# A change to a kernel

A Trainium2 kernel in raw Bass. Each change is traced through the code before it is run; then its result is given, and at the end why.

## The inputs

From the reference program:

~~~python
D_MODEL = 1024
BATCH = 1
SEQ = 512
DEPTH = 1
D_MIX = D_MODEL
N_DN_HEADS = 4
DN_HEAD_DIM = 128
D_DN = N_DN_HEADS * DN_HEAD_DIM
CONV_K = 4
CHUNK = 64
POOL_WINDOWS = (2, 4, 8, 16)
N_POOL_GROUPS = len(POOL_WINDOWS)
D_POOL = D_MIX - D_DN
POOL_GROUP_DIM = D_POOL // N_POOL_GROUPS
D_IN_PROJ = 4 * D_DN + 2 * N_DN_HEADS + D_POOL
SPLITS = (3 * D_DN, 4 * D_DN, 4 * D_DN + N_DN_HEADS, 4 * D_DN + 2 * N_DN_HEADS)
N_EXPERTS = 32
TOP_K = 4
D_EXPERT = D_MODEL
SWIGLU_LIMIT = 7.0
SWIGLU_ALPHA = 1.702
MOE_BLOCK = 256
RMS_EPS = 1e-6
L2_EPS = 1e-6
kernel_name = 'hybrid_deltanet_pool_moe_block'
_drawn_inputs = setup_inputs
def setup_inputs(seed: int = 0) -> dict:
    key = jax.random.key(seed)
    ks = jax.random.split(key, 18)
    L = DEPTH
    f32 = jnp.float32
    def nrm(k, shape, scale):
        return jax.random.normal(k, shape, f32) * scale
    x = nrm(ks[0], (BATCH, SEQ, D_MODEL), 1.0)
    attn_norm_w = 1.0 + nrm(ks[1], (L, D_MODEL), 0.02)
    w_in = nrm(ks[2], (L, D_MODEL, D_IN_PROJ), D_MODEL ** -0.5)
    conv_w = nrm(ks[3], (L, CONV_K, 3 * D_DN), CONV_K ** -0.5)
    a_log = jnp.log(jax.random.uniform(ks[4], (L, N_DN_HEADS), f32, 1.0, 16.0))
    dt = jnp.exp(jax.random.uniform(ks[5], (L, N_DN_HEADS), f32, math.log(1e-3), math.log(1e-1)))
    dt_bias = dt + jnp.log(-jnp.expm1(-dt))
    dn_norm_w = 1.0 + nrm(ks[6], (L, DN_HEAD_DIM), 0.02)
    pool_w = nrm(ks[7], (L, N_POOL_GROUPS, POOL_GROUP_DIM, POOL_GROUP_DIM), POOL_GROUP_DIM ** -0.5)
    pool_scale = 1.0 + nrm(ks[8], (L, D_POOL), 0.1)
    w_out = nrm(ks[9], (L, D_MIX, D_MODEL), D_MIX ** -0.5)
    ffn_norm_w = 1.0 + nrm(ks[10], (L, D_MODEL), 0.02)
    w_router = nrm(ks[11], (L, D_MODEL, N_EXPERTS), D_MODEL ** -0.5)
    b_router = nrm(ks[12], (L, N_EXPERTS), 0.01)
    w_gate_up = nrm(ks[13], (L, N_EXPERTS, D_MODEL, 2 * D_EXPERT), D_MODEL ** -0.5)
    b_gate_up = nrm(ks[14], (L, N_EXPERTS, 2 * D_EXPERT), 0.01)
    w_down = nrm(ks[15], (L, N_EXPERTS, D_EXPERT, D_MODEL), D_EXPERT ** -0.5)
    b_down = nrm(ks[16], (L, N_EXPERTS, D_MODEL), 0.01)
    final_norm_w = 1.0 + nrm(ks[17], (D_MODEL,), 0.02)
    return {'x': x, 'attn_norm_w': attn_norm_w, 'w_in': w_in, 'conv_w': conv_w,
            'a_log': a_log, 'dt_bias': dt_bias, 'dn_norm_w': dn_norm_w,
            'pool_w': pool_w, 'pool_scale': pool_scale, 'w_out': w_out,
            'ffn_norm_w': ffn_norm_w, 'w_router': w_router, 'b_router': b_router,
            'w_gate_up': w_gate_up, 'b_gate_up': b_gate_up, 'w_down': w_down,
            'b_down': b_down, 'final_norm_w': final_norm_w}
def setup_inputs(seed=0):
    import zlib
    import numpy as np
    out = dict(_drawn_inputs(seed))
    spreads = {}
    factors = {'b_gate_up': 8.0, 'b_down': 8.0, 'final_norm_w': 2.871}
    for name, (base, spread) in spreads.items():
        noise = np.random.default_rng([zlib.crc32(name.encode()), seed]).standard_normal(out[name].shape)
        drawn = base * np.exp(spread * noise) if base else spread * noise
        out[name] = __import__('jax').numpy.asarray(drawn.astype(out[name].dtype))
    for name, factor in factors.items():
        out[name] = (out[name] * factor).astype(out[name].dtype)
    return out
~~~

## The kernel

This version passes the check below. Parts that the changes do not touch are left out, as marked.

~~~python
import math
from contextlib import ExitStack
import concourse.bass as bass
from concourse import mybir
F32, I32, U32, BF16 = mybir.dt.float32, mybir.dt.int32, mybir.dt.uint32, mybir.dt.bfloat16
ALU, ACT, AX = mybir.AluOpType, mybir.ActivationFunctionType, mybir.AxisListType
P = 128
D = 1024
T = 512
TB = T // P
KD = D // P
H = 4
CONV = 4
CH = 64
NCH = T // CH
# ... lines 16 to 19 left out
E, TOPK = 32, 4
SLOTS = 32
Q = P // SLOTS
QD = D // Q
MAXB = T * TOPK // SLOTS + E
# ... lines 25 to 27 left out
OOB = 4096.0
UNIT = 2 * D
NGU = KD
NU = KD + KD // 2
RING = 20
AHEAD = 4
EARLY = 2
def moe_block(nc, x, attn_norm_w, w_in, conv_w, a_log, dt_bias, dn_norm_w, pool_w, pool_scale, w_out,
              ffn_norm_w, w_router, b_router, w_gate_up, b_gate_up, w_down, b_down, final_norm_w,
              out, pair_rows, x1_rows):
    ctx = ExitStack()
    with ctx:
        def sb(name, shape, dt=F32):
            return ctx.enter_context(nc.sbuf_tensor(name, shape, dt))
        def sem(name):
            return ctx.enter_context(nc.semaphore(name))
        ring = sb("ring", [P, RING * UNIT])
        late = ring[:, EARLY * UNIT:]
# ... lines 46 to 55 left out
        qkv = room(0, NQKV, T)
        qs, ks, vs = qkv[:, 0:H], qkv[:, H:2 * H], qkv[:, 2 * H:]
        UU = room(2048, NC, P)
        WT = room(4096, NC, 2, CH)
        zs = room(6144, H, T)
        win = room(8192, 3, KD * 256).rearrange("p n (k c) -> p n k c", k=KD)
        h2 = room(8192, TB, D)
        junk = room(14400, D)
        GUM, NG, BI, AT, TM, YM = [room(14336 + 1024 * i, NC, CH) for i in range(6)]
        KKD, TRv = YM, YM
        sqq = room(20480, H, T)
        VTOK = room(20480, NC, P)
        wout = room(14336, KD, D)
        pbuf = room(22528, 4, PAD + T)
        KTOK = room(24640, NC, P)
        cbuf = [room(26688 + 512 * i, T) for i in range(2)]
        ba_part = room(27904, T)
        osq = room(27904, P)
        h2T = room(24576, KD, T)
        braw = ring[:, UNIT:UNIT + 768]
        bias_part = ring[:, UNIT + 768:UNIT + 1920].rearrange("p (n c) -> p n c", n=3)
        QKT = ring[:, UNIT:UNIT + 1024].rearrange("p (c f) -> p c f", c=NC)
        STs = ring[:, UNIT + 1024:UNIT + 1536].rearrange("p (a b d) -> p a b d", a=2, b=2)
        DIAG = ring[:, UNIT + 1536:2 * UNIT].rearrange("p (c f) -> p c f", c=4)
        X0, HOMES = 16, 18
        xs = ring[:, X0 * UNIT:HOMES * UNIT].rearrange("p (b d) -> p b d", b=TB)
        taken = [HOMES * UNIT]
        def early(*dims, dt=F32):
            n = math.prod(dims) // (2 if dt == BF16 else 1)
            v = ring[:, taken[0]:taken[0] + n]
            taken[0] += n
            assert taken[0] <= RING * UNIT
            v = v if dt == F32 else v.bitcast(dt)
            names = "abc"[:len(dims)]
            return v if len(dims) == 1 else v.rearrange(f"p ({' '.join(names)}) -> p {' '.join(names)}",
                                                        **dict(zip(names, dims)))
        hbuf = sb("hbuf", [P, KD * T])
        hT = hbuf[:, :].rearrange("p (k t) -> p k t", k=KD)
        cat = sb("cat", [P, KD * T])
        catT = cat[:, :].rearrange("p (k t) -> p k t", k=KD)
        xdiag = cat[:, 0:TB * P].rearrange("p (b i) -> p b i", b=TB)
        DX = cat[:, 0:1024].rearrange("p (c f) -> p c f", c=NC)
        TRk = DX
        TR = cat[:, 1024:2048].rearrange("p (c f) -> p c f", c=NC)
        lg_part = cat[:, 1536:2048]
        aux = sb("aux", [P, 2304])
# ... lines 102 to 106 left out
        h2p = [v.bitcast(BF16).rearrange("p (b d) -> p b d", b=TB) for v in (
            hbuf[:, 0:TB * D // 2], hbuf[:, TB * D // 2:], aux[:, 0:TB * D // 2])]
        cst = early(8, P)
        ident, ones, same, lowS, causal, later, first, second = [cst[:, i, :] for i in range(8)]
        E3 = sb("E3", [96, SLOTS], BF16)
        iotas = room(27712, 3, CH).bitcast(I32)
        iotaf = sb("iotaf", [P, T + SLOTS])
# ... lines 114 to 116 left out
        pcol = sb("pcol", [P, 61])
        NANW, NCV, NDN, NPS = 0, 8, 56, 57
        sm = sb("sm", [P, 48])
        epsc = sb("epsc", [P, 2])
# ... lines 121 to 130 left out
        bch = sb("bch", [P, 2, 2])
        bcr = sb("bcr", [P, 2 * H + E])
        shared = early(2 * (PAD + T))
        pool_t = shared[:, :].rearrange("p (a b) -> p a b", a=2)
        fnw = shared[:, 0:D]
        bias3 = cat[0:96, 0:3 * D // 2].bitcast(BF16)
# ... lines 137 to 140 left out
        tk = early(4, TB, TOPK)
        oh, ohw = [cat[:, a:a + 512].rearrange("p (b e k) -> p b e k", b=TB, e=E) for a in (2560, 3072)]
        maskf = cat[:, 3712:3840].rearrange("p (b e) -> p b e", b=TB)
        chn = cat[:, 3584:3712].rearrange("p (b e) -> p b e", b=TB)
        nbi = early(E, dt=I32)
# ... lines 146 to 149 left out
        rank = sb("rank", [P, TB, E])
        gi = early(TB, E, 2)
        tab = sb("tab", [1, 3 * E + 1 + 2 * P], I32)
        USED, VISIT = E + 1 + 2 * P, 2 * E + 1 + 2 * P
        key = cat[:, 2336:2400].rearrange("p (n e) -> p n e", n=2)
        kcol = early(4)
        pml = cat[:, 2048:2304].rearrange("p (n c) -> p n c", n=2)
        hot = cat[:, 1536:1792].bitcast(BF16).rearrange("p (b q s) -> p b q s", b=TB, q=Q)
        gip = sb("gip", [P, TB, E, 6], BF16)
        gie = sb("gie", [P, TB, 6], BF16)
        selu = sb("selu", [96, SLOTS], BF16)
        seld = sb("seld", [96, SLOTS], BF16)
        xgT = cat[:, 2304:2560]
        gc, sg, uc, act_, actT = [cat[:, a:a + 256].rearrange("p (n c) -> p n c", n=2)
# ... lines 164 to 170 stand in the diff
        def bank(b, a=None):
            v = ps[:, b, :]
            return v.rearrange("p (a b) -> p a b", a=a) if a else v
        def gu_bank(half):
            return (0, 3)[half]
        def quarter(v, q, half):
            return v.rearrange("p s (j r) -> p s j r", r=P)[:, :, 4 * half:4 * half + 4, SLOTS * q:SLOTS * (q + 1)]
        def bc(v, n, at):
            return v.unsqueeze(at).to_broadcast([*v.shape[:at], n, *v.shape[at:]])
        x_in = [sem(f"x_in{i}") for i in range(TB)]
        par_in, wba_in, bc_in, pool_router_in, fnw_in, wout_in, braw_in = [sem(n) for n in (
            "par_in", "wba_in", "bc_in", "pool_router_in", "fnw_in", "wout_in", "braw_in")]
        win_in = [sem(f"win_in{i}") for i in range(3)]
        slot_in = [sem(f"slot_in{i}") for i in range(RING)]
# ... lines 185 to 192 stand in the diff
            "gin_ok", "gexp_in", "gln_in", "g_ok", "gcum_ps", "gcs_ok", "gex_ok", "spread_ok")]
        prep_ps, ktok_ps, vtok_ps = [sem(n) for n in (
            "prep_ps", "ktok_ps", "vtok_ps")]
        dx_ok, dexp_ok, nk_ok, rt_ok, rr_ok, ktok_ok, tr0_ok, tm_ok = [sem(n) for n in (
            "dx_ok", "dexp_ok", "nk_ok", "rt_ok", "rr_ok", "ktok_ok", "tr0_ok", "tm_ok")]
        qkt_ok, sqq_ok, nq_ok, vtok_ok, y_ps, ym_ok, tr_ps, tr_ok, trkv_ok = [sem(n) for n in (
            "qkt_ok", "sqq_ok", "nq_ok", "vtok_ok", "y_ps", "ym_ok", "tr_ps", "tr_ok", "trkv_ok")]
        u_ps, u_ok, w_ps, w_ok, kdn_ok, ws_ps, vn_ok, su_ps, st_ok, o_ps, o_ok = [sem(n) for n in (
            "u_ps", "u_ok", "w_ps", "w_ok", "kdn_ok", "ws_ps", "vn_ok", "su_ps", "st_ok", "o_ps", "o_ok")]
        intra_ok, osq_ok, oms_ok, ort_ok, diag_ok, dtr_ps, cat_ok = [sem(n) for n in (
# ... lines 203 to 205 left out
        pool_ps, pooled_ok, op_ps, x1_ok, s2_ok, h2_ok, h2t_ps, h2t_lo, lg_ps = [sem(n) for n in (
            "pool_ps", "pooled_ok", "op_ps", "x1_ok", "s2_ok", "h2_ok", "h2t_ps", "h2t_lo", "lg_ps")]
        top_ok, texp_ok, mask_ok, rank_ps, ebc_ok, tab_ps, tab_ok = [sem(n) for n in (
            "top_ok", "texp_ok", "mask_ok", "rank_ps", "ebc_ok", "tab_ps", "tab_ok")]
        info_step, slot_ok, seld_ok, sel_step, hot_ok, gat_ps, idx_ps, gu_half, xgt_ok = [sem(n) for n in (
            "info_step", "slot_ok", "seld_ok", "sel_step", "hot_ok", "gat_ps", "idx_ps", "gu_half", "xgt_ok")]
        gub_used, w_used, gc_ok, uc_step, sg_ok, act_ok, actt_ok, dnb_used, ys_ok, scattered, rowi_ok = [sem(n) for n in (
            "gub_used", "w_used", "gc_ok", "uc_step", "sg_ok", "act_ok", "actt_ok", "dnb_used", "ys_ok",
            "scattered", "rowi_ok")]
        fin_sum, fin_sq, fin_rt, fin_o, stored, act_step = [sem(n) for n in (
# ... lines 216 to 222 stand in the diff
                n[0] += 1
                ins.then_inc(s, 1)
                eng.wait_ge(s, start + n[0])
            link.n = n
            return link
        def unit_src(e, u):
            if u < NGU:
                return w_gate_up[0, bass.ds(e, 1), u * P:(u + 1) * P, :].rearrange("a p c -> (a p) c")
            c = 2 * (u - NGU)
            return w_down[0, bass.ds(e, 1), c * P:(c + 2) * P, :].rearrange("a (c p) n -> p (a c) n", c=2)
        def unit_dst(slot, u):
            v = ring[:, slot * UNIT:(slot + 1) * UNIT]
            return v if u < NGU else v.rearrange("p (c n) -> p c n", c=2)
        def slot_of(j, u):
            return (NU * j + u) % RING, (NU * j + u) // RING
        block = ctx.enter_context(nc.Block())
# ... lines 239 to 245 stand in the diff
            return ps[:, b:b + 2, :].rearrange("p a (c f) -> p (a c) f", f=f)
        def group(a):
            return slice(NC // 2 * a, NC // 2 * (a + 1))
        def colb(v, n):
            return bc(v, n, 2)
        def mask(v, n):
            return bc(v, n, 1)
        @block.sync
        def _(sp):
            for b in range(TB):
                sp.dma_start(xs[:, b, :], x[0, b * P:(b + 1) * P, :]).then_inc(x_in[b], 16)
            w_in_v = w_in[0].rearrange("(k p) c -> p k c", p=P)
            pieces = (H * P, H * P + 256, 0, 256, 2 * H * P, 2 * H * P + 256, C_P, C_P + 256, C_Z, C_Z + 256)
            def load_piece(n):
                sp.dma_start(win[:, n % 3], w_in_v[:, :, bass.ds(pieces[n], 256)]).then_inc(win_in[n % 3], 16)
# ... lines 261 to 272 left out
                sp.dma_start(unit_dst(slot, u), unit_src(e, u)).then_inc(slot_in[slot], 16)
            load_unit(0, 0, 0)
            sp.wait_ge(proj_ps, 2)
            load_piece(3)
            sp.wait_ge(bias_ok, 1)
# ... lines 278 to 286 stand in the diff
            load_unit(0, 8, 8)
            sp.wait_ge(pool_mix, 4)
            sp.dma_start(fnw, ffn_norm_w.to_broadcast([P, D])).then_inc(fnw_in, 16)
            load_unit(1, 1, 13)
            sp.wait_ge(ws_ps, NCH - 1)
# ... lines 292 to 298 left out
            load_unit(0, 5, 5)
            sp.wait_ge(op_ps, 2 * TB)
            sp.wait_ge(bias_out, 6 * 16)
            sp.dma_start(cat[0:96, 0:1024], bias_rows[0].rearrange("(r c) -> r c", r=96)).then_inc(bias_home, 16)
            sp.dma_start(cat[0:96, 1024:1536], bias_rows[1].rearrange("(r c) -> r c", r=96)).then_inc(bias_home, 16)
# ... lines 304 to 309 stand in the diff
                load_unit(n // NU, n % NU, n)
            sp.wait_ge(h2p_ok, 3 * TB)
            for n in (6, 7):
                load_unit(n // NU, n % NU, n)
            sp.wait_ge(stored, 16)
            for n in range(X0, HOMES):
                load_unit(n // NU, n % NU, n)
            sp.wait_ge(tab_ok, 1)
            sp.wait_ge(gi_ok, 1)
            for n in range(HOMES, RING):
                load_unit(n // NU, n % NU, n)
            def refill(e):
                used = sp.value_load(tab[0:1, e + USED:e + USED + 1], min_val=0, max_val=MAXB * NU)
                following = {ne: sp.value_load(tab[0:1, VISIT + e + ne:VISIT + e + ne + 1], min_val=0, max_val=E - 1)
                             for ne in (1, 2) if e + ne < E}
                for u in range(NU):
                    n = NU * e + u + RING
                    if n >= NU * E:
                        continue
                    landed = n - AHEAD
                    sp.wait_ge(w_used, used + (u + 1))
                    sp.wait_ge(slot_in[landed % RING], (landed // RING + 1) * 16)
# ... lines 332 to 348 stand in the diff
            G = nc.gpsimd
            link = chain(pool, pool_step)
            imprecise = dict(allow_small_or_imprecise_dtypes=True)
            G.iota(iotas[:, 0, :], pattern=[[1, CH]], base=0, channel_multiplier=0).then_inc(iota_ok, 1)
            G.iota(iotas[:, 1, :], pattern=[[0, CH]], base=0, channel_multiplier=1).then_inc(iota_ok, 1)
            G.iota(iotaf[:, :], pattern=[[1, T + SLOTS]], base=0, channel_multiplier=0, **imprecise).then_inc(iota_ok, 1)
            G.iota(rowbase[:, :], pattern=[[TOPK * P, TB]], base=-int(OOB), channel_multiplier=TOPK,
                   **imprecise).then_inc(iota_ok, 1)
            G.iota(pidx[:, :], pattern=[[0, 1]], base=0, channel_multiplier=1, **imprecise).then_inc(iota_ok, 1)
            G.memset(epsc[:, 0:1], RMS_EPS).then_inc(const_ok, 1)
            G.memset(epsc[:, 1:2], L2_EPS).then_inc(const_ok, 1)
# ... lines 360 to 367 left out
            G.affine_select(out=ident, in_=ident, compare_op=ALU.not_equal, fill=1.0, base=0,
                            pattern=[[-1, P]], channel_multiplier=1).then_inc(const_ok, 1)
            for dst, src, cmp, up in ((lowS, ones, ALU.is_gt, 1), (causal, same, ALU.is_ge, 1), (later, same, ALU.is_gt, -1)):
                G.affine_select(out=dst, in_=src, compare_op=cmp, fill=0.0, base=0,
                                pattern=[[up, P]], channel_multiplier=-up).then_inc(const_ok, 1)
            for q in range(Q):
                r = slice(SLOTS * q, SLOTS * (q + 1))
                link(G.memset(S4[r, :], 0.0))
                ins = G.affine_select(out=S4[r, :], in_=S4[r, :], compare_op=ALU.not_equal, fill=1.0, base=0,
                                      pattern=[[-1, SLOTS]], channel_multiplier=1)
                if q < Q - 1:
                    link(ins)
                else:
                    ins.then_inc(const_ok, 1)
            for g in range(3):
                link(G.memset(E3[32 * g:32 * g + 32, :], 0.0))
                link(G.affine_select(out=E3[32 * g:32 * g + 32, :], in_=E3[32 * g:32 * g + 32, :],
                                     compare_op=ALU.not_equal, fill=1.0, base=0, pattern=[[-1, SLOTS]],
                                     channel_multiplier=1))
            pool.wait_ge(const_ok, 6)
            link(G.tensor_copy(cstb[:, 0, :], lowS))
            link(G.tensor_copy(cstb[:, 1, :], ones))
            for q in range(Q):
# ... lines 391 to 396 stand in the diff
                ins = G.tensor_copy(pieces[:, n, :], braw)
                if n < 2:
                    link(ins)
                    link(G.tensor_tensor(braw, braw, pieces[:, n, :], ALU.subtract))
                else:
                    ins.then_inc(bias_ok, 1)
            pool.wait_ge(lvl_ok, 1)
            pool.wait_ge(g_ok, 1)
            G.tensor_tensor(GUM, mask(cz, NC), colb(gt[:, 8], CH), ALU.mult).then_inc(spread_ok, 1)
            pool.wait_ge(gcs_ok, 1)
# ... lines 407 to 412 stand in the diff
                while s < w:
                    dst = pool_t[:, i % 2]
                    link(G.tensor_tensor(dst[:, PAD:], src[:, PAD:], src[:, PAD - s:PAD + T - s], ALU.add))
                    src, s, i = dst, 2 * s, i + 1
# ... lines 417 to 435 left out
            over_choices(bc(bc(iotaf[:, 0:TOPK], E, 1), TB, 1), chn)
            link(G.tensor_tensor(gi[:, :, :, 1], maskb[:, :, :], bc(rowbase[:, :], E, 2), ALU.mult))
            link(G.tensor_tensor(gi[:, :, :, 1], gi[:, :, :, 1], chn, ALU.add))
            pool.wait_ge(top_ok, 2)
            over_choices(bc(tk[:, 3], E, 2), gi[:, :, :, 0])
            for n in range(3):
                ins = G.tensor_copy(gip[:, :, :, 2 * n:2 * n + 2], gi[:, :, :, :])
                if n < 2:
                    link(ins)
                    link(G.tensor_tensor(gi[:, :, :, :], gi[:, :, :, :], gip[:, :, :, 2 * n:2 * n + 2], ALU.subtract))
# ... lines 446 to 462 stand in the diff
            link = chain(act, act_step)
            def row(v):
                return v.rearrange("p a t -> p (a t)")
            def param(row, n, src):
                act.dma_start(prow[row:row + n, :], src).then_inc(par_in, 16)
            param(NANW, KD, attn_norm_w.rearrange("l (k p) -> (l k) p", p=P))
# ... lines 469 to 471 left out
            act.wait_ge(const_ok, 2)
            link(A(sm[:, 8:9], epsc[:, 0:1], ACT.Sqrt))
            for b in range(TB):
                act.wait_ge(x_in[b], 16)
                link(A(junk, xs[:, b, :], ACT.Square, accum_out=sm[:, b:b + 1]))
                A(sm[:, 4 + b:5 + b], sm[:, b:b + 1], ACT.Sqrt, scale=1.0 / D, bias=epsc[:, 0:1]).then_inc(std_ok, 1)
            act.wait_ge(pcol_ok, 1)
            for k in range(2, KD):
                act.wait_ge(xt_ps, k + 1)
                A(hT[:, k, :], bank(k if k < KD - 1 else 2), ACT.Copy, scale=pcol[:, NANW + k:NANW + k + 1]).then_inc(hraw_ok, 1)
            def tap(m):
                n = tap_of(m)
                act.wait_ge(proj_ps, m + 1)
                A(cbuf[m % 2], bank(m % 2), ACT.Copy,
                  scale=pcol[:, NCV + n_conv * NQKV + n:NCV + n_conv * NQKV + n + 1]).then_inc(tap_ok, 1)
            def silu(m):
                act.wait_ge(conv_ok, m + 1)
                A(qkv[:, tap_of(m), :], cbuf[m % 2], ACT.Silu).then_inc(silu_ok, 1)
            def keep_pool(g):
                act.wait_ge(proj_ps, NQKV + g + 1)
                A(pbuf[:, g, PAD:], bank((NQKV + g) % 2), ACT.Copy).then_inc(silu_ok, 1)
            def silu_z(h):
                act.wait_ge(proj_ps, NQKV + H + h + 1)
                A(zs[:, h, :], bank((NQKV + H + h) % 2), ACT.Silu).then_inc(silu_ok, 1)
            def keep_k_tokens(a):
                act.wait_ge(ktok_ps, a + 1)
                for i in range(2):
                    c = NC // 2 * a + 4 * i
                    A(KTOK[:, c:c + 4], bank(6 + i, 4), ACT.Copy).then_inc(ktok_ok, 1)
            def keep_v_tokens(a):
                act.wait_ge(vtok_ps, a + 1)
                for i in range(2):
                    c = NC // 2 * a + 4 * i
                    A(VTOK[:, c:c + 4], bank(6 + i, 4), ACT.Copy).then_inc(vtok_ok, 1)
            def keep_inverse(s, a):
                act.wait_ge(tr_ps, 2 * s + a + 1)
                A(TR[:, group(a)], bank(3 + 2 * a, 8), ACT.Copy, scale=-1.0).then_inc(tr_ok, 1)
            def keep_u(a):
                act.wait_ge(u_ps, a + 1)
                for i in range(2):
                    c = NC // 2 * a + 4 * i
                    A(UU[:, c:c + 4], bank((2, 6)[a] + i, 4), ACT.Copy).then_inc(u_ok, 1)
            def keep_w(a):
                act.wait_ge(w_ps, a + 1)
                for hh in range(2):
                    A(WT[:, group(a), hh, :], bank(4 + hh, 8), ACT.Copy).then_inc(w_ok, 1)
            def squares_o(n):
                act.wait_ge(o_ok, n + 1)
                for c in (2 * n, 2 * n + 1):
                    ins = A(osq, UU[:, c, :], ACT.Square, accum_out=so[:, 0, c:c + 1])
                    if c == 2 * n:
                        link(ins)
                    else:
                        ins.then_inc(osq_ok, 1)
                        act.wait_ge(osq_ok, n + 1)
            def keep_intra(n):
                act.wait_ge(o_ps, n + 1)
                A(UU[:, 2 * n:2 * n + 2], bank(7, 4)[:, 2:4], ACT.Copy).then_inc(intra_ok, 1)
            def root_o(b):
                act.wait_ge(oms_ok, b + 1)
                A(so[:, 2, 4 * b:4 * b + 4], so[:, 1, 4 * b:4 * b + 4], ACT.Sqrt).then_inc(ort_ok, 1)
            def keep_pooled(g):
                act.wait_ge(pool_ps, g + 1)
                A(catT[:, H + g, :], bank(5), ACT.Copy, scale=pcol[:, NPS + g:NPS + g + 1]).then_inc(pooled_ok, 1)
# ... lines 536 to 538 left out
            A(gt[:, 2], gt[:, 1], ACT.Exp).then_inc(gexp_in, 1)
            A(gt[:, 3], gt[:, 10], ACT.Exp, scale=-1.0).then_inc(gexp_in, 1)
            A(gt[:, 4, 0:2], bch[:, 1], ACT.Exp).then_inc(gexp_in, 1)
# ... lines 542 to 544 left out
            A(gt[:, 6], gt[:, 5], ACT.Ln).then_inc(gexp_in, 1)
# ... lines 546 to 550 left out
            A(gex[:, :, :], gcs[:, :, :], ACT.Exp).then_inc(gex_ok, 1)
            tap(4)
            silu(4)
            for a in range(2):
                act.wait_ge(dx_ok, a + 1)
                A(DX[:, group(a)], DX[:, group(a)], ACT.Exp).then_inc(dexp_ok, 1)
            tap(5)
            act.wait_ge(nk_ok, 1)
            A(nk[:, 1], nk[:, 0], ACT.Sqrt, bias=epsc[:, 1:2]).then_inc(rt_ok, 1)
# ... lines 560 to 567 left out
            for h in range(H):
                A(sqq[:, h], qs[:, h], ACT.Square).then_inc(sqq_ok, 1)
# ... lines 570 to 622 left out
            for b in range(TB):
# ... lines 624 to 626 left out
                link(A(ps[:, 2:4, :].rearrange("p a b -> p (a b)"), xs[:, b, :], ACT.Square, accum_out=sm[:, 20 + b:21 + b]))
                A(sm[:, 24 + b:25 + b], sm[:, 20 + b:21 + b], ACT.Sqrt, scale=1.0 / D, bias=epsc[:, 0:1]).then_inc(s2_ok, 1)
            for b in range(TB):
                act.wait_ge(h2_ok, b + 1)
                A(h2p[0][:, b, :], h2[:, b, :], ACT.Copy).then_inc(h2p_ok, 1)
                act.wait_ge(h2t_ps, 2 * b + 2)
                A(h2T[:, 4:8, b * P:(b + 1) * P], bank(5 + 2 * (b % 2), 4), ACT.Copy).then_inc(h2t_hi, 1)
            for b in range(TB):
                act.wait_ge(less_ok, b + 1)
                A(h2p[1][:, b, :], h2[:, b, :], ACT.Copy).then_inc(h2p_ok, 1)
            act.wait_ge(top_ok, 1)
            A(tk[:, 1], tk[:, 2], ACT.Exp).then_inc(texp_ok, 1)
            for b in range(TB):
                act.wait_ge(less_ok, TB + b + 1)
                A(h2p[2][:, b, :], h2[:, b, :], ACT.Copy).then_inc(h2p_ok, 1)
            act.wait_ge(tab_ok, 1)
            blocks = act.value_load(tab[0:1, E:E + 1], min_val=E, max_val=MAXB)
            def activate(g):
                for half in range(2):
                    act.wait_ge(gc_ok, 2 * g + (half + 1))
                    A(sg[:, half], gc[:, half], ACT.Sigmoid, scale=ALPHA).then_inc(sg_ok, 1)
                act.wait_ge(w_used, g * NU + NU)
                act.wait_ge(slot_ok, g + 1)
                act.wait_ge(scattered, g * 16)
# ... lines 651 to 660 stand in the diff
        def _(dve):
            V = nc.vector
            link = chain(dve, dve_step)
            def step(ins, s, count):
                ins.then_inc(s, 1)
                dve.wait_ge(s, count)
# ... lines 667 to 685 left out
            def rstd_diagonal(b):
                dve.wait_ge(const_ok, 3)
                dve.wait_ge(std_ok, b + 1)
                link(V.reciprocal(sm[:, 8 + b:9 + b], sm[:, 4 + b:5 + b]))
                V.tensor_scalar(xdiag[:, b, :], ident, sm[:, 8 + b:9 + b], None, ALU.mult).then_inc(xdiag_ok, 1)
            rstd_diagonal(0)
            rstd_diagonal(1)
            dve.wait_ge(pcol_ps, 1)
            step(V.tensor_copy(pcol[:, :], ps[:, 7, 0:61]), pcol_ok, 1)
# ... lines 695 to 701 stand in the diff
                if k >= 2:
                    dve.wait_ge(hraw_ok, k - 1)
                V.tensor_tensor(hT[:, k, :], hT[:, k, :], bank(7), ALU.mult).then_inc(ht_ok, 1)
            def turned(a):
                V.transpose(TM[:, group(a)].rearrange("p c f -> p (c f)"),
# ... lines 707 to 710 left out
            def conv(m):
                t, n = cbuf[m % 2], tap_of(m)
                dve.wait_ge(tap_ok, m + 1)
                for j in range(1, CONV):
                    at = NCV + (n_conv - j) * NQKV + n
                    ins = V.scalar_tensor_tensor(out=t[:, j:], in0=bank(m % 2)[:, 0:T - j], scalar=pcol[:, at:at + 1],
                                                 in1=t[:, j:], op0=ALU.mult, op1=ALU.add)
                    if j < n_conv:
                        link(ins)
                    else:
                        ins.then_inc(conv_ok, 1)
# ... lines 722 to 727 left out
            dve.wait_ge(part_ps, 1)
            V.tensor_copy(ba_part, bank(6)).then_inc(part_ok, 1)
# ... lines 730 to 733 left out
            step(V.reciprocal(icnt[:, :], icnt[:, :]), lvl_ok, 1)
# ... lines 735 to 739 left out
            link(V.tensor_tensor(chunked(gt[:, 0]), ba[:, :, 1, :], bc(bch[:, 0], NCH, 1), ALU.add))
            link(V.tensor_scalar(gt[:, 1], gt[:, 0], -1.0, None, ALU.mult))
            step(V.tensor_tensor(gt[:, 1], gt[:, 1], gt[:, 0], ALU.min), gin_ok, 1)
            conv(1)
            dve.wait_ge(gexp_in, 3)
            step(V.tensor_scalar(gt[:, 5], gt[:, 2], 1.0, None, ALU.add), gln_in, 1)
# ... lines 746 to 756 left out
            step(V.scalar_tensor_tensor(out=chunked(gt[:, 8]), in0=chunked(gt[:, 7]), scalar=-1.0,
                                        in1=bc(gt[:, 4, 0:2], NCH, 1), op0=ALU.mult, op1=ALU.mult), g_ok, 1)
# ... lines 759 to 761 left out
            for hh in range(2):
                r = slice(CH * hh, CH * (hh + 1))
                ins = V.tensor_tensor(gcs[r, 1], gcs[r, 1], gcs[r, 0], ALU.subtract)
                if hh == 0:
                    link(ins)
                else:
                    step(ins, gcs_ok, 1)
# ... lines 769 to 776 left out
            step(V.tensor_reduce(nk[:, 0], KKD, AX.X, ALU.add), nk_ok, 1)
# ... lines 778 to 780 left out
            step(V.tensor_tensor(kcs[:, 0], nk[:, 2], gt[:, 9], ALU.mult), rr_ok, 1)
# ... lines 782 to 830 left out
            step(V.tensor_scalar(nq[:, :], nq[:, :], L2_EPS, P * RMS_EPS, ALU.add, ALU.mult), nq_ok, 1)
# ... lines 832 to 849 left out
            def state(n):
                dve.wait_ge(su_ps, n)
                su = ps[:, 2:4, 0:2 * P].rearrange("p a (b d) -> p a b d", b=2)
                if n == 1:
                    step(V.tensor_copy(state_view(n), su), st_ok, n)
                else:
                    step(V.tensor_tensor(state_view(n), STs, su, ALU.add), st_ok, n)
# ... lines 857 to 860 left out
            def output(n):
                dve.wait_ge(intra_ok, n)
                for a in range(2):
                    c = 2 * n + a
                    ins = V.scalar_tensor_tensor(out=UU[:, c, :], in0=bank(7, 4)[:, a], scalar=gex[:, 0, c:c + 1],
                                                 in1=UU[:, c, :], op0=ALU.mult, op1=ALU.add)
                ins.then_inc(o_ok, 1)
# ... lines 868 to 877 left out
            def merged(b):
                dve.wait_ge(dtr_ps, b + 1)
                dve.wait_ge(silu_ok, NQKV + 2 * H)
                V.scalar_tensor_tensor(out=catT[:, 0:H, b * P:(b + 1) * P], in0=bank(4 + b % 2, H), scalar=pcol[:, NDN:NDN + 1],
# ... lines 882 to 919 left out
            for b in range(TB):
                for half in range(2):
                    n = 2 * b + half
                    dve.wait_ge(op_ps, n + 1)
                    v = xs[:, b, 512 * half:512 * (half + 1)]
# ... lines 925 to 927 left out
                link(V.reciprocal(sm[:, 40 + b:41 + b], sm[:, 24 + b:25 + b]))
                V.scalar_tensor_tensor(out=h2[:, b, :], in0=xs[:, b, :], scalar=sm[:, 40 + b:41 + b], in1=fnw,
# ... lines 930 to 933 left out
            dve.wait_ge(part_ps, 2)
            V.tensor_copy(lg_part, bank(4)).then_inc(part_ok, 1)
            dve.wait_ge(lg_ps, 1)
            link(V.tensor_tensor(lgs[:, :, :], ps[:, 0, 0:TB * E].rearrange("p (b e) -> p b e", b=TB),
                                 bc(bcr[:, 2 * H:], TB, 1), ALU.add))
# ... lines 939 to 941 left out
            link(V.tensor_copy(tk[:, 0], i8[:, :, 0:TOPK]))
            step(V.tensor_tensor(tk[:, 2], v8[:, :, 0:TOPK], bc(v8[:, :, 0], TOPK, 2), ALU.subtract), top_ok, 1)
            link(V.tensor_tensor(oh[:, :, :, :], bc(bc(iotaf[:, 0:E], TB, 1), TOPK, 3), bc(tk[:, 0], E, 2), ALU.is_equal))
            link(V.tensor_reduce(maskf, oh[:, :, :, :], AX.X, ALU.add))
            step(V.tensor_copy(maskb[:, :, :], maskf), mask_ok, 1)
# ... lines 947 to 949 left out
            step(V.tensor_tensor(tk[:, 3], tk[:, 1], bc(nbf[:, 0, 8:8 + TB], TOPK, 2), ALU.mult), top_ok, 2)
# ... lines 951 to 955 left out
            link(V.tensor_scalar(nbf[:, 0, :], ps[:, 1, TB * E:(TB + 1) * E], float(SLOTS - 1), None, ALU.add))
            link(V.tensor_copy(nbi[:, :], nbf[:, 0, :]))
            link(V.tensor_scalar(nbi[:, :], nbi[:, :], SLOTS.bit_length() - 1, None, ALU.arith_shift_right))
            link(V.tensor_copy(nbf[:, 0, :], nbi[:, :]))
            link(V.tensor_scalar(nbf[:, 0, :], nbf[:, 0, :], 1.0, None, ALU.max))
            link(V.scalar_tensor_tensor(out=key[:, 0, :], in0=nbf[:, 0, :], scalar=float(E), in1=iotaf[:, 0:E],
# ... lines 962 to 969 left out
            link(V.tensor_scalar(kcol[:, 2:3], kcol[:, 0:1], -2.0, float(2 * E + 1), ALU.mult, ALU.add))
# ... lines 971 to 976 left out
            step(V.tensor_copy(pml[:, 1, :], pidx[:, 0:1].to_broadcast([P, P])), ebc_ok, 1)
# ... lines 978 to 988 left out
            link(V.tensor_scalar(ebc[:, 2:3], ebc[:, 0:1], float(E), float(T), ALU.is_ge, ALU.mult))
            link(V.scalar_tensor_tensor(out=ebc[:, 3:4], in0=ebc[:, 3:4], scalar=float(SLOTS), in1=ebc[:, 2:3],
                                        op0=ALU.mult, op1=ALU.add))
            link(V.tensor_scalar(ebc[:, 1:2], ebc[:, 3:4], float(T), None, ALU.min))
            link(V.tensor_scalar(ebc[:, 0:1], ebc[:, 0:1], float(E - 1), None, ALU.min))
            link(V.tensor_scalar(key[:, 1, :], iotaf[:, 0:E], ebc[:, 0:1], None, ALU.is_equal))
            link(V.tensor_tensor(key[:, 1, :], key[:, 1, :], key[:, 0, :], ALU.mult))
            step(V.tensor_reduce(ebc[:, 0:1], key[:, 1, :], AX.X, ALU.add), ebc_ok, 2)
            link(V.tensor_copy(tab[0:1, VISIT:VISIT + E], key[0:1, 0, :]))
            link(V.memset(tab[0:1, 0:1], 0))
            link(V.tensor_copy(tab[0:1, 1:E + 1], nbf[0:1, 2, :]))
            dve.wait_ge(tab_ps, 2)
            link(V.tensor_copy(tab[0:1, E + 1:USED], ps[0:1, 2, 0:2 * P]))
            step(V.tensor_scalar(tab[0:1, USED:VISIT], nbf[0:1, 2, :], float(NU), float(-NU), ALU.mult, ALU.add), tab_ok, 1)
            def make_hot(g, count):
                e = dve.value_load(tab[0:1, bass.ds(g + (E + 1), 1)], min_val=0, max_val=E - 1)
                s0 = dve.value_load(tab[0:1, bass.ds(g + (E + 1 + P), 1)], min_val=0, max_val=T)
                V.tensor_copy(selu[:, :], E3[:, bass.ds(e, 1)].to_broadcast([96, SLOTS])).then_inc(sel_step, 1)
                V.tensor_copy(gie[:, :, :], gip[:, :, bass.ds(e, 1), :].rearrange("p b a c -> p b (a c)")).then_inc(sel_step, 1)
                slots = bc(bc(iotaf[:, bass.ds(s0, SLOTS)], Q, 1), TB, 1)
                mine = bc(bc(rank[:, :, bass.ds(e, 1)].rearrange("p b a -> p (b a)"), Q, 2), SLOTS, 3)
                dve.wait_ge(sel_step, count * 2)
                step(V.tensor_tensor(hot[:, :, :, :], slots, mine, ALU.is_equal), hot_ok, count)
# ... lines 1012 to 1015 left out
                V.transpose(xgT, ps[:, 2, 0:QD]).then_inc(xgt_ok, 1)
            rows_T(1)
            blocks = dve.value_load(tab[0:1, E:E + 1], min_val=E, max_val=MAXB)
            def swiglu(g):
# ... lines 1020 to 1028 stand in the diff
                make_hot(g + 1, g + 2)
                for half in range(2):
                    n = 2 * g + half
                    if half == 0:
                        dve.wait_ge(gu_half, g + 1)
                    else:
                        dve.wait_ge(w_used, g * NU + NGU)
                    b = gu_bank(half)
                    V.tensor_scalar(gc[:, half], ps[:, b, 0:P], LIMIT, None, ALU.min).then_inc(gc_ok, 1)
                    step(V.tensor_scalar(uc[:, half], ps[:, b, P:2 * P], -LIMIT, LIMIT, ALU.max, ALU.min),
                         uc_step, n * 2 + 1)
                    dve.wait_ge(gc_ok, n + 1)
                    step(V.scalar_tensor_tensor(out=uc[:, half], in0=uc[:, half], scalar=1.0, in1=gc[:, half], op0=ALU.add,
                                                op1=ALU.mult), uc_step, n * 2 + 2)
                    dve.wait_ge(sg_ok, n + 1)
                    step(V.tensor_tensor(act_[:, half], uc[:, half], sg[:, half], ALU.mult), act_ok, n + 1)
                    V.transpose(actT[:, half], act_[:, half]).then_inc(actt_ok, 1)
# ... lines 1046 to 1066 stand in the diff
            mm, tr = nc.tensor.matmul, nc.tensor.transpose
            def x_transposed(b, k, to):
                return tr(bank(to)[:, b * P:(b + 1) * P], xs[:, b, k * P:(k + 1) * P], ident)
            pe.wait_ge(const_ok, 3)
            for b in range(TB):
                pe.wait_ge(x_in[b], 16)
                for k in range(KD - 1):
                    last = x_transposed(b, k, k)
                    if b == TB - 1:
                        last.then_inc(xt_ps, 1)
                if b == 1:
                    pe.wait_ge(par_in, 16 * 4)
                    tr(ps[:, 7, 0:61], prow[:, :], ident[0:61, 0:61]).then_inc(pcol_ps, 1)
            pe.wait_ge(const_ok, 6)
            pe.wait_ge(pcol_ok, 1)
            for b in range(TB):
                pe.wait_ge(xdiag_ok, b + 1)
                last = mm(bank(7)[:, b * P:(b + 1) * P], ones, xdiag[:, b, :], start=True, stop=True)
            last.then_inc(rrow_ps, 1)
            pe.wait_ge(hraw_ok, 1)
            for b in range(TB):
                last = x_transposed(b, KD - 1, 2)
            last.then_inc(xt_ps, 1)
            def project(m, lo=0, hi=KD):
# ... lines 1091 to 1098 left out
                for k in range(lo, hi):
                    if m == 0:
                        pe.wait_ge(ht_ok, k + 1)
                    last = mm(bank(m % 2), win[:, piece % 3, k, m % 2 * P:(m % 2 + 1) * P], hT[:, k, :], start=k == 0,
# ... lines 1103 to 1123 left out
            def four_chunks(out, w, src, s):
                for k in range(KD):
                    q = k % Q
                    last = mm(out[SLOTS * q:SLOTS * (q + 1), :], w[:, k, :], src[:, k, :], start=k < Q, stop=k >= Q)
# ... lines 1128 to 1258 left out
            four_chunks(bank(6), wba, hT, part_ps)
            project(1)
            pe.wait_ge(const_ok, 7)
            pe.wait_ge(part_ok, 1)
# ... lines 1263 to 1385 left out
            four_chunks(bank(4), wrt, h2T, part_ps)
            pe.wait_ge(part_ok, 2)
# ... lines 1388 to 1402 left out
            def gather(count, free):
# ... lines 1404 to 1406 left out
                for b in range(TB):
                    for n in range(3):
                        for q in range(Q):
# ... lines 1410 to 1413 left out
            def numbers(free):
                if free is not None:
                    pe.wait_ge(slot_ok, free)
# ... lines 1417 to 1424 left out
            pe.wait_ge(bias_home, 2 * 16)
            def expert_block(g, e):
                def landed(u):
                    slot, turn = slot_of(e, u)
                    pe.wait_ge(slot_in[slot], (turn + 1) * 16)
                    return ring[:, slot * UNIT:(slot + 1) * UNIT].rearrange("p (s c) -> p s c", s=2)
                bias = bias3[:, 0:2 * D].rearrange("p (s c) -> p s c", s=2)
                pe.wait_ge(xgt_ok, g + 1)
                pe.wait_ge(actt_ok, 2 * g)
                for half in range(2):
                    for q in range(Q):
# ... lines 1436 to 1438 left out
                for half in range(2):
                    for u in range(NGU):
                        w = landed(u)
                        for q in range(Q):
# ... lines 1443 to 1445 left out
                        if half:
                            last.then_inc(w_used, 1)
# ... lines 1448 to 1453 left out
                for q in range(Q):
                    last = mm(ps[SLOTS * q:SLOTS * (q + 1), 1, 0:QD], seld[:, :],
                              bias3[:, 2 * D + q * QD:2 * D + (q + 1) * QD], start=True, stop=False)
                last.then_inc(dnb_used, 1)
                for u in range(NGU, NU):
                    w = landed(u)
                    pe.wait_ge(actt_ok, 2 * g + (1 if u < NGU + 2 else 2))
                    for i in range(2):
                        c = 2 * (u - NGU) + i
                        for q in range(Q):
# ... lines 1464 to 1466 left out
                    last.then_inc(w_used, 1)
            for e in range(E):
                lo = pe.value_load(tab[0:1, e:e + 1], min_val=0, max_val=MAXB)
                hi = pe.value_load(tab[0:1, e + 1:e + 2], min_val=0, max_val=MAXB)
                with pe.Fori(lo, hi) as g:
# ... lines 1472 to 1474 left out
def kernel(**inputs):
# ... lines 1476 to 1484 left out
    args.append(nc.dram_tensor("out_dram", (1, T, D), F32, kind="ExternalOutput").ap())
# ... lines 1486 to 1490 left out
~~~

## The check

Each version is built for the chip and then run in the instruction-level simulator with its race detector on. The run must end, and the outputs must be finite and agree with the reference within bounds. A version can fail by a data race, a semaphore race, a deadlock, NaN or inf, wrong values, a read of memory that it has not written, or a refusal by the build. The simulator fills memory that was never written with NaN and refuses most reads of bytes that still belong to an earlier tile.

## Change 1, to the kernel above

~~~diff
--- before.py
+++ after.py
@@ -164,7 +164,7 @@
                                   for a in (2560, 2816, 3072, 3328, 3584)]
         ys = cat[:, 3840:4096]
         wslot = sb("wslot", [P, 2])
-        rowj = sb("rowj", [P, 1], I32)
+        rowj = sb("rowj", [P, 2], I32)
         rowi = sb("rowi", [P, 1], I32)
         qcol = sb("qcol", [P, 1], I32)
         ps = ctx.enter_context(nc.psum_tensor("ps", [P, 8, 512], F32))
@@ -185,8 +185,8 @@
         y_in = [sem(f"y_in{i}") for i in range(TB)]
         iota_ok, const_ok, lvl_ok, pool_step, pool_mix, bias_ok = [sem(n) for n in (
             "iota_ok", "const_ok", "lvl_ok", "pool_step", "pool_mix", "bias_ok")]
-        std_ok, xdiag_ok, pcol_ps, pcol_ok, xt_ps, ht_ok, hraw_ok, hraw2_ok, rrow_ps = [sem(n) for n in (
-            "std_ok", "xdiag_ok", "pcol_ps", "pcol_ok", "xt_ps", "ht_ok", "hraw_ok", "hraw2_ok", "rrow_ps")]
+        std_ok, xdiag_ok, pcol_ps, pcol_ok, xt_ps, ht_ok, hraw_ok, rrow_ps = [sem(n) for n in (
+            "std_ok", "xdiag_ok", "pcol_ps", "pcol_ok", "xt_ps", "ht_ok", "hraw_ok", "rrow_ps")]
         proj_ps, tap_ok, conv_ok, silu_ok, ba_ps, dve_step = [sem(n) for n in (
             "proj_ps", "tap_ok", "conv_ok", "silu_ok", "ba_ps", "dve_step")]
         gin_ok, gexp_in, gln_in, g_ok, gcum_ps, gcs_ok, gex_ok, spread_ok = [sem(n) for n in (
@@ -216,7 +216,7 @@
             "fin_sum", "fin_sq", "fin_rt", "fin_o", "stored", "act_step")]
         h2t_hi, bias_out, bias_home, gi_ok, less_ok, h2p_ok = [sem(n) for n in (
             "h2t_hi", "bias_out", "bias_home", "gi_ok", "less_ok", "h2p_ok")]
-        part_ps, part_ok = [sem(n) for n in ("part_ps", "part_ok")]
+        part_ps, part_ok, zeroed = [sem(n) for n in ("part_ps", "part_ok", "zeroed")]
         def chain(eng, s, start=0):
             n = [0]
             def link(ins):
@@ -239,7 +239,11 @@
         y_pairs = pair_rows.rearrange("(t k q) c -> t (k q c)", k=TOPK, q=Q)
         n_conv = CONV - 1
         LEVELS = 5
-        bias_rows = (pair_rows[0:384, :].rearrange("r c -> (r c)"), pair_rows[384:576, :].rearrange("r c -> (r c)"))
+        bias_rows = (x1_rows[0:96, :].rearrange("r c -> (r c)"), x1_rows[96:144, :].rearrange("r c -> (r c)"))
+        x1_quarters = x1_rows.rearrange("t (q c) -> (t q) c", q=Q)
+        zeros = cat[:, 2048:2048 + D]
+        pairs_in = ring[:, 4 * UNIT:12 * UNIT].rearrange("p (b c) -> p b c", b=TB)
+        assert all(not 4 <= slot_of(E - 1, u)[0] < 12 for u in range(NU))
         def tap_of(m):
             return m + H if m < H else (m - H if m < 2 * H else m)
         def pair_bank(b, f):
@@ -278,9 +282,13 @@
             for i in range(3):
                 sp.dma_start(bias_rows[0].rearrange("(n p c) -> n p c", n=3, p=P)[i], bias_part[:, i, 0:256]).then_inc(bias_out, 16)
                 sp.dma_start(bias_rows[1].rearrange("(n p c) -> n p c", n=3, p=P)[i], bias_part[:, i, 256:]).then_inc(bias_out, 16)
+            sp.wait_ge(const_ok, 8)
             for n in range(4, 10):
                 sp.wait_ge(proj_ps, 2 * (n - 2))
                 load_piece(n)
+                if n < 4 + TB:
+                    sp.dma_start(y_pairs[(n - 4) * P:(n - 3) * P, :].rearrange("t (k c) -> t k c", k=TOPK),
+                                 bc(zeros, TOPK, 1)).then_inc(zeroed, 16)
             sp.wait_ge(u_ps, 2)
             sp.dma_start(wout[:, :, :], w_out[0].rearrange("(k p) c -> p k c", p=P)).then_inc(wout_in, 16)
             sp.wait_ge(proj_ps, 18)
@@ -304,6 +312,7 @@
             for n in (9, 10, 11, 12):
                 load_unit(n // NU, n % NU, n)
             sp.wait_ge(h2_ok, TB)
+            sp.wait_ge(bias_home, 2 * 16)
             sp.dma_start(x1_rows.rearrange("(b p) d -> p b d", p=P), xs).then_inc(stored, 16)
             sp.wait_ge(part_ps, 2)
             for n in (14, 15):
@@ -332,17 +341,20 @@
                     load_unit(following[n // NU - e], n % NU, n % RING)
             for e in range(E - 1):
                 refill(e)
+            others = sp.value_load(tab[0:1, E - 1:E], min_val=E - 1, max_val=MAXB)
+            sp.wait_ge(w_used, others * NU)
+            sp.wait_ge(scattered, others * 16)
+            for b in range(TB):
+                sp.dma_start(pairs_in[:, b], y_pairs[b * P:(b + 1) * P, :]).then_inc(y_in[b], 16)
             blocks = sp.value_load(tab[0:1, E:E + 1], min_val=E, max_val=MAXB)
             sp.wait_ge(w_used, blocks * NU)
             sp.dma_start(fnw, final_norm_w.rearrange("(a n) -> a n", a=1).to_broadcast([P, D])).then_inc(fnw_in, 16)
+            sp.wait_ge(scattered, blocks * 16)
             for b in range(TB):
                 sp.dma_start(xs[:, b, :], x1_rows[b * P:(b + 1) * P, :]).then_inc(y_in[b], 16)
-            sp.wait_ge(scattered, blocks * 16)
-            for b in range(TB):
-                sp.dma_start(ring[:, b * TOPK * D:(b + 1) * TOPK * D], y_pairs[b * P:(b + 1) * P, :]).then_inc(y_in[b], 16)
             for b in range(TB):
                 sp.wait_ge(fin_o, b + 1)
-                sp.dma_start(out[0, b * P:(b + 1) * P, :], ring[:, b * TOPK * D:b * TOPK * D + D]).then_inc(stored, 16)
+                sp.dma_start(out[0, b * P:(b + 1) * P, :], xs[:, b, :]).then_inc(stored, 16)
             sp.wait_ge(stored, 16 * (TB + 1))
         @block.gpsimd
         def _(pool):
@@ -391,6 +403,7 @@
                 link(G.memset(qcol[SLOTS * q:SLOTS * (q + 1), :], q))
             link(G.memset(pool_t[:, :, 0:PAD], 0.0))
             link(G.memset(pbuf[:, :, 0:PAD], 0.0))
+            G.memset(zeros, 0.0).then_inc(const_ok, 1)
             pool.wait_ge(braw_in, 2 * 16)
             pieces = bias_part.bitcast(BF16)
             for n in range(3):
@@ -407,6 +420,7 @@
             G.tensor_tensor(NG, mask(negC, NC), colb(gcs[:, 0], CH), ALU.subtract).then_inc(spread_ok, 1)
             pool.wait_ge(rr_ok, 1)
             G.tensor_tensor(BI, mask(identC, NC), colb(kcs[:, 0], CH), ALU.mult).then_inc(spread_ok, 1)
+            pool.wait_ge(zeroed, TB * 16)
             for g, w in enumerate(WINDOWS):
                 pool.wait_ge(silu_ok, NQKV + g + 1)
                 src, s, i = pbuf[:, g], 1, 0
@@ -446,17 +460,23 @@
                 else:
                     ins.then_inc(gi_ok, 1)
             pool.wait_ge(tab_ok, 1)
+            pool.wait_ge(stored, 16)
+            others = pool.value_load(tab[0:1, E - 1:E], min_val=E - 1, max_val=MAXB)
             blocks = pool.value_load(tab[0:1, E:E + 1], min_val=E, max_val=MAXB)
-            with pool.Fori(0, blocks) as g:
+            def scatter_block(g, into, n, op):
                 pool.wait_ge(slot_ok, g + 1)
                 pool.wait_ge(scattered, g * 16)
-                G.tensor_tensor(rowi[:, :], rowj[:, :], qcol[:, :], ALU.add).then_inc(rowi_ok, 1)
+                G.tensor_tensor(rowi[:, :], rowj[:, n:n + 1], qcol[:, :], ALU.add).then_inc(rowi_ok, 1)
                 pool.wait_ge(rowi_ok, g + 1)
                 pool.wait_ge(ys_ok, g + 1)
-                limit = pool.snap(g + T * TOPK * Q)
+                limit = pool.snap(g + T * Q * (1 if n else TOPK))
                 G.indirect_dma_start(
-                    out=pair_rows, out_offset=bass.IndirectOffsetOnAxis(ap=rowi[:, 0:1], axis=0),
-                    in_=ys, in_offset=None, bounds_check=limit, oob_is_err=False).then_inc(scattered, 16)
+                    out=into, out_offset=bass.IndirectOffsetOnAxis(ap=rowi[:, 0:1], axis=0),
+                    in_=ys, in_offset=None, bounds_check=limit, oob_is_err=False, **op).then_inc(scattered, 16)
+            with pool.Fori(0, others) as g:
+                scatter_block(g, pair_rows, 0, {})
+            with pool.Fori(others, blocks) as g:
+                scatter_block(g, x1_quarters, 1, dict(compute_op=ALU.add))
         @block.scalar
         def _(act):
             A = nc.scalar.activation
@@ -651,10 +671,10 @@
                 A(ys, ps[:, 1, 0:QD], ACT.Copy, scale=wslot[:, 0:1]).then_inc(ys_ok, 1)
             with act.Fori(0, blocks) as g:
                 activate(g)
+            link(A(sm[:, 36:37], epsc[:, 0:1], ACT.Sqrt))
             for b in range(TB):
                 act.wait_ge(fin_sum, b + 1)
-                base = b * TOPK * D + D
-                A(ring[:, base:base + D], xs[:, b, :], ACT.Square, accum_out=sm[:, 28 + b:29 + b]).then_inc(fin_sq, 1)
+                A(pairs_in[:, b, D:2 * D], xs[:, b, :], ACT.Square, accum_out=sm[:, 28 + b:29 + b]).then_inc(fin_sq, 1)
                 act.wait_ge(fin_sq, b + 1)
                 A(sm[:, 32 + b:33 + b], sm[:, 28 + b:29 + b], ACT.Sqrt, scale=1.0 / D, bias=epsc[:, 0:1]).then_inc(fin_rt, 1)
         @block.vector
@@ -695,7 +715,7 @@
             rstd_diagonal(2)
             for k in range(2):
                 dve.wait_ge(xt_ps, k + 1)
-                step(V.tensor_scalar(hT[:, k, :], bank(k), pcol[:, NANW + k:NANW + k + 1], None, ALU.mult), hraw2_ok, k + 1)
+                link(V.tensor_scalar(hT[:, k, :], bank(k), pcol[:, NANW + k:NANW + k + 1], None, ALU.mult))
             rstd_diagonal(3)
             dve.wait_ge(rrow_ps, 1)
             for k in range(KD):
@@ -1020,9 +1040,11 @@
                 dve.wait_ge(idx_ps, g + 1)
                 dve.wait_ge(ys_ok, g)
                 step(V.tensor_reduce(wslot[:, :], ps[:, 7, 0:6].rearrange("p (n c) -> p c n", n=3), AX.X, ALU.add),
-                     info_step, g + 1)
+                     info_step, g * 2 + 1)
                 dve.wait_ge(rowi_ok, g)
-                V.tensor_scalar(rowj[:, :], wslot[:, 1:2], OOB, float(Q), ALU.add, ALU.mult).then_inc(slot_ok, 1)
+                step(V.tensor_scalar(rowj[:, 0:1], wslot[:, 1:2], OOB, float(Q), ALU.add, ALU.mult), info_step, g * 2 + 2)
+                V.tensor_scalar(rowj[:, 1:2], rowj[:, 0:1], 4, 2, ALU.arith_shift_right,
+                                ALU.logical_shift_left).then_inc(slot_ok, 1)
                 dve.wait_ge(dnb_used, g)
                 step(V.tensor_copy(seld[:, :], selu[:, :]), seld_ok, g + 1)
                 dve.wait_ge(gub_used, g + 1)
@@ -1046,21 +1068,18 @@
                 rows_T(g + 2)
             with dve.Fori(0, blocks) as g:
                 swiglu(g)
+            for b in range(TB):
+                dve.wait_ge(y_in[b], 16)
+                for k in range(1, TOPK):
+                    link(V.tensor_tensor(pairs_in[:, b, 0:D], pairs_in[:, b, 0:D], pairs_in[:, b, k * D:(k + 1) * D], ALU.add))
+            for b in range(TB):
+                dve.wait_ge(y_in[b], 32)
+                step(V.tensor_tensor(xs[:, b, :], xs[:, b, :], pairs_in[:, b, 0:D], ALU.add), fin_sum, b + 1)
             dve.wait_ge(fnw_in, 32)
-            for b in range(TB):
-                dve.wait_ge(y_in[b], 32)
-                for k in range(TOPK):
-                    y = ring[:, (b * TOPK + k) * D:(b * TOPK + k + 1) * D]
-                    ins = V.tensor_tensor(xs[:, b, :], xs[:, b, :], y, ALU.add)
-                    if k < TOPK - 1:
-                        link(ins)
-                    else:
-                        step(ins, fin_sum, b + 1)
             for b in range(TB):
                 dve.wait_ge(fin_rt, b + 1)
                 link(V.reciprocal(sm[:, 44 + b:45 + b], sm[:, 32 + b:33 + b]))
-                V.scalar_tensor_tensor(out=ring[:, b * TOPK * D:b * TOPK * D + D], in0=xs[:, b, :],
-                                       scalar=sm[:, 44 + b:45 + b], in1=fnw, op0=ALU.mult,
+                V.scalar_tensor_tensor(out=xs[:, b, :], in0=xs[:, b, :], scalar=sm[:, 44 + b:45 + b], in1=fnw, op0=ALU.mult,
                                        op1=ALU.mult).then_inc(fin_o, 1)
         @block.tensor
         def _(pe):
~~~

### Trace

1. The hunks in order.
   - `rowj` grows to `[P, 2]` int32.
   - `hraw2_ok` goes, and `zeroed` comes.
   - `bias_rows` moves from `pair_rows` to `x1_rows`. New views: `x1_quarters`, `zeros` (cat columns 2048 to 3071), `pairs_in` (ring slots 4 to 11), and an assert.
   - sync: a wait on `const_ok` 8 and four zero DMAs into `y_pairs`.
   - sync: a `bias_home` wait before the `x1_rows` store.
   - sync tail: `others`, early pair loads on `y_in`, `x1` loads after the last scatter, output from `xs`.
   - gpsimd: zeros memset, `zeroed` wait, `stored` wait, two scatter loops, the second accumulating into `x1_quarters`.
   - scalar: an extra Sqrt, and Square scratch moved to `pairs_in`.
   - vector: `link` for `step`, two `rowj` columns with `info_step` at two per block, and a new tail sum with waits at `y_in` 16 and then 32.

2. `hraw2_ok`: `link` also increments a semaphore and waits for it, so the vector engine still waits for both `hT` writes before the multiply. A reader of the old name in left-out lines cannot be seen.

3. Bias staging. `x1_rows[0:96]` holds 96*1024 = 98304 values, equal to 384*256; `x1_rows[96:144]` holds 49152, equal to 192*256. The split by n=3, p=128 gives 256 and 128 columns, as the DMAs need. Could the store of x1 overwrite bias rows still being read? `sp.wait_ge(bias_home, 2 * 16)` stands before it and counts both reads in full. Closed.

4. Zeros. Printed `const_ok` increments: two epsc, ident, three selects, S4, then zeros, giving 8. The links before the memset make it last. Sync waits for 8 before the first zero DMA. The next printed writer of cat 2048 onward is `keep_pooled` (`catT[:, H + g]`), behind `pool_ps`; the pool mixing comes after `pool.wait_ge(zeroed, TB * 16)`, which counts all four DMAs. The DMA shapes are [128, 4, 1024] on both sides. Some uses of cat views are left out.

5. Does the `zeroed` wait close a cycle? The DMAs go out at n = 4 to 7, the last after `proj_ps` 10. Pool's next work waits for `silu_ok` at NQKV+1 = 13 anyway, and the `spread_ok` increments come before the wait. No cycle shows.

6. `rowj`. For token t and choice k, column 0 is 16t + 4k. Shift right 4 and left 2 gives 4t; with q the range is 0 to 2047. An empty slot gives 16384, then 4096, above the limit 2048 + g (g below 96). Both operations are shifts on int32, and the operands are int32. `info_step` runs 1, 2 for g=0, 3, 4 for g=1, and so on. `slot_ok` is raised by the second column's write, after the first is waited for. The rewrite waits for `rowi_ok` g. Closed.

7. Two scatter loops. `tab[E-1]` is the block count before the last visited expert, at least 31. The loops cover 0 to others-1 and others to blocks-1, and `pool.wait_ge(scattered, g * 16)` continues across both. The Trainium skill's DMA page warns that accumulating scatters need unique indices and a wait between DMAs on the same bytes. One expert names a token once, and the wait serialises the blocks. Accumulate goes from gpsimd, as that page requires. The store of x1 is waited for through `stored` 16. Pairs of the last expert stay zero in `pair_rows`. Closed.

8. `pairs_in` overlay. The last expert's units are 372 to 383: slots 12 to 19, then 0 to 3. Slots 4 to 11 last hold units 364 to 371 of visit position 30. `sp.wait_ge(w_used, others * NU)` means every block before the last expert has used all 12 units. `refill(30)` has already issued 380 to 383, so the last expert is not starved. No write race here.

9. `y_in` under the new tail. Sync issues for each b:
   `sp.dma_start(pairs_in[:, b], ...).then_inc(y_in[b], 16)`
   then waits for `w_used` at blocks*NU, issues `fnw`, waits for `scattered` at blocks*16, and issues
   `sp.dma_start(xs[:, b, :], x1_rows[...]).then_inc(y_in[b], 16)`.
   Vector waits `dve.wait_ge(y_in[b], 16)` and adds pair columns, later waits for 32. Before the change both DMAs fed the same semaphores, but the only printed vector wait was for 32, the sum of both.

10. Must the pairs DMA be complete before the xs DMA starts? `w_used` comes from the PE's matmuls on slots 0 to 3 and 12 to 19, and `scattered` from the pool's writes of the last blocks. Neither chain reads `pairs_in` or waits for `y_in`. The vector engine reaches its `y_in` wait only after its swiglu loop, and nothing in the sync tail waits for that wait. So no edge runs from the pairs completion, or from the vector's 16-wait, to the xs issue.

11. Does the shared issuing queue order them? The DMA page of the Trainium skill says no: completion is not FIFO per issuing engine, and of two DMAs in flight on one semaphore, early engine completions of the second can fill the count of the first. With pairs at 13 of 16 and xs at 3, the wait for 16 passes while part of `pairs_in[:, b]` has not landed. The wait for 16 can thus be met by different increments, and the xs increment is not ordered after it. In likely timing, a whole expert's work lies between, yet it is time and not a wait that separates them. The wait for 32 is sound, since it needs both in full.

12. The remaining tail. `fin_sum` for b follows the xs add; Square writes `pairs_in[:, b, D:2D]`, which the vector finished reading before `fin_sum`. The in-place final scale of `xs` follows `fin_rt`, itself after the Square of that b. Output reads `xs` after `fin_o`. `fnw_in` 32 is waited for before use. The extra Sqrt reads initialised `epsc` and writes `sm` column 36, which no printed line reads.

13. Weighing. Indices, the zero fill, overlay and accumulation all close. One fault stands: `dve.wait_ge(y_in[b], 16)` shares its semaphore with a second DMA whose issue nothing orders after that wait. It is an ambiguity of increments rather than a certain wrong value, so values would probably come out right in simulated time, while a race check that follows ordering would object to the semaphore. The data hazard on `pairs_in` follows from the same wait and ranks behind it. The forecast is a semaphore race on `y_in`; a pass remains possible if the check counts the two DMAs on the sync queue as ordered.

Verdict before the run: it fails with a semaphore race (chance of passing: 35 in 100).

### Result

The version failed with a semaphore race.

~~~text
SemaphoreRace: SP (I-4273) increments semaphore 134:y_in0 from 16 to 32 and is not ordered after DVE (I-5698)'s wait for it >= 16, which can be met by SP (I-4253) (incremented it to 16) and also by this update: on hardware the wait may pass after either.
~~~

## Trying a fix

Step 11 found this fault: I-4253 is the `pairs_in` load of b = 0, I-4273 the `x1_rows` load into `xs`, I-5698 the vector wait for 16. The `x1_rows` load must be issued behind the counted 16, for every b; one sync wait supplies that without another semaphore.

~~~diff
--- before.py
+++ after.py
@@ -352,4 +352,5 @@
             sp.wait_ge(scattered, blocks * 16)
             for b in range(TB):
+                sp.wait_ge(y_in[b], 16)
                 sp.dma_start(xs[:, b, :], x1_rows[b * P:(b + 1) * P, :]).then_inc(y_in[b], 16)
             for b in range(TB):
~~~

The second increment of each `y_in[b]` now comes after the full 16 that the vector wait counts, so only the pairs load can meet that wait. No cycle arises: those loads are already issued and wait for nothing further. The wait for 32 stays a total. The remaining risk is a second fault in the new tail, in the accumulating scatter or in left-out users of `zeros`; the printed orderings of `stored`, `zeroed` and `scattered` hold, so a pass is likely. Chance of passing: 85 in 100.

The patched version passed the check.

The run confirms that the wait on `y_in[b]` before each `x1_rows` load removes the race, for every b (the patched version was not run on a chip). It cures the fault. It gives up one overlap: the load into `xs` can no longer be in flight beside the pairs load of the same b or of an earlier b, since sync passes its waits in program order. A semaphore of its own for the `x1_rows` loads would keep that overlap.

## Why change 1 failed

For a wait for at least a count, an uncounted increment is safe when it is ordered after the wait, or after the increments that the wait counted. The Trainium skill's DMA page gives the reason: a second DMA's early engine completions can fill the first one's count. Before the change vector waited only for the total of 32. On a chip vector could add parts of `pairs_in` that have not landed (not run).

The trace in hindsight. The forecast was right. Steps 9 to 11 decided it: shared `y_in[b]`, no edge from the 16-wait to the xs issue, and no completion order from the shared queue.

Step 10 is false in one detail: "nothing in the sync tail waits for that wait" is too broad, since `sp.wait_ge(fin_o, b + 1)` depends on vector having passed it. That wait comes after the xs issues, so the conclusion stands.

The result settles the doubt left in step 13, whether the two DMAs on the sync queue count as ordered: for this wait they do not. Steps 2 and 4 rested partly on left-out lines. The patched version keeps the zero fill, `rowj`, the overlay and the accumulating scatter, so those closings agree with a simulator pass.

To carry over. When a load tail is split so that a consumer waits for a first DMA alone, check that no later DMA increments the same semaphore unless its issue is ordered after that wait or after the first DMA's full count; the issuing queue does not give that order.
